# A change to a kernel

A Trainium2 kernel in raw Bass. Each change is traced through the code before it is run; then its result is given, and at the end why.

## The inputs

From the reference program:

~~~python
D_MODEL = 1024
BATCH = 1
SEQ = 256
DEPTH = 2
GRID_W = 64
CTX_LEN = 256
HEAD_DIM = 64
MIX_WIDTH = D_MODEL
A_HEADS = 6
A_KV = 2
A_WINDOW = 128
A_BLOCK = 128
B_HEADS = 4
B_KV = 2
B_BLOCK = 128
C_HEADS = 6
NA_KH = 8
NA_KW = 16
D_FF = 2816
ROPE_THETA = 10000.0
EPS = 1e-6
N_MOD = 9
NEG = -1e30
KV_WIDTHS = (A_KV, A_KV, B_KV, B_KV, C_HEADS, C_HEADS)
W_IN_COLS = MIX_WIDTH + sum(KV_WIDTHS) * HEAD_DIM
DEPTH_2 = 1
RWKV_HEADS = 8
RWKV_HEAD_DIM = 64
RWKV_DIM = RWKV_HEADS * RWKV_HEAD_DIM
RWKV_W_LORA = 64
RWKV_A_LORA = 64
RWKV_G_LORA = 128
RWKV_GN_EPS = 64e-5
MLA_HEADS = 8
MLA_Q_LORA = 256
MLA_KV_LORA = 128
MLA_NOPE_DIM = 64
MLA_ROPE_DIM = 32
MLA_V_DIM = 64
MLA_DIM = MLA_HEADS * MLA_V_DIM
ROPE_BASE = 10000.0
DIFF_HEADS = 4
DIFF_QK_DIM = 64
DIFF_V_DIM = 2 * DIFF_QK_DIM
DIFF_DIM = DIFF_HEADS * DIFF_V_DIM
REL_BUCKETS = 32
REL_MAX_DISTANCE = 128
CONV_WIDTH = 3
N_BRANCHES = 3
Q_BLOCK = 128
NORM_EPS = 1e-6
MLA_COLS = MLA_Q_LORA + MLA_KV_LORA + MLA_ROPE_DIM
def setup_inputs(seed=0):
    out = dict(first_inputs(seed))
    for name, value in second_inputs(seed + 1).items():
        if name != "x":
            out[name + "_2"] = value
    return out
def setup_inputs(seed=0):
    import zlib
    import numpy as np
    out = dict(_drawn_inputs(seed))
    spreads = {}
    factors = {'norm_ffn1': 8.0,
     'norm_mix': 8.0,
     'q_norm_glob': 8.0,
     'k_norm_glob': 8.0,
     'sink_win': 8.0,
     'rpb_nbr': 8.0,
     'norm_ffn2': 8.0,
     'b_gate_2': 2.699,
     'rwkv_w2_2': 38.654,
     'rwkv_a0_2': 5.447,
     'rwkv_k_k_2': 22.506,
     'rwkv_k_a_2': 3.374,
     'rwkv_ln_w_2': 16.006,
     'rwkv_ln_b_2': 36.051,
     'mla_q_norm_2': 8.0,
     'mla_kv_norm_2': 7.249,
     'diff_subln_2': 12.447,
     'ffn_conv_b_2': 13.861,
     'norm_ffn_2': 5.307}
    for name, (base, spread) in spreads.items():
        noise = np.random.default_rng([zlib.crc32(name.encode()), seed]).standard_normal(out[name].shape)
        drawn = base * np.exp(spread * noise) if base else spread * noise
        out[name] = jnp.asarray(drawn.astype(out[name].dtype))
    for name, factor in factors.items():
        out[name] = (out[name] * factor).astype(out[name].dtype)
    return out
~~~

## The kernel

This version passes the check below. Parts that the changes do not touch are left out, as marked.

~~~python
import numpy as np
import concourse.bass as bass
from concourse import mybir
from concourse.alu_op_type import AluOpType as ALU
F32 = mybir.dt.float32
F32R = mybir.dt.float32r
I32 = mybir.dt.int32
ACT = mybir.ActivationFunctionType
AX = mybir.AxisListType
P = 128
D = 1024
KC = D // P
S = 256
T = 2 * S
FF = 2816
FC = FF // P
L1 = 2
HD = 64
# ... lines 19 to 22 left out
NBR_ROWS = 4
NBR_COLS = 64
NBR_DR = 2 * NBR_ROWS - 1
RPB_W = 31
SKEW = 128
# ... lines 28 to 36 left out
APART = 16
LAMBDA_INIT = 0.8 - 0.6
# ... lines 39 to 57 left out
    base = {"win": 0, "glob": 6 * HD, "nbr": 10 * HD}
# ... lines 59 to 76 left out
        self.at, self.n = {}, 0
    def add(self, name, width):
        self.at[name] = self.n
# ... lines 80 to 110 left out
VC = vector_columns()
# ... lines 112 to 159 left out
    kc = np.arange(NBR_COLS)[None, :]
# ... lines 161 to 193 left out
def phases():
    out = []
    for l in range(L1):
        up = [k for k in range(1, FC) if k % UP_BODY or k >= FC - 4]
        down = range(0, 14, 2)
# ... lines 199 to 204 left out
    at = L1 * ADA_PANELS * P * ADA_TILES * P
    g, j = 0, ADA_FIRST
    for p in out:
        p.offset, p.first, p.first_ada = at, g, j
# ... lines 209 to 213 left out
PHASES, STREAM_SIZE = phases()
PHASE = {p.name: p for p in PHASES}
# ... lines 216 to 337 left out
class Engine:
    def __init__(self, nc, queue, name):
        self.q, self.sem, self.n, self.seen = queue, nc.alloc_semaphore(name), 0, {}
    def after(self, *marks):
        for m in marks:
            if m is None:
                continue
            if isinstance(m, list):
                self.after(*m)
                continue
            sem, value = m
            if self.seen.get(sem.name, 0) < value:
                self.q.wait_ge(sem, value)
                self.seen[sem.name] = value
    def do(self, instruction):
        self.n += 1
        instruction.then_inc(self.sem, 1)
        return (self.sem, self.n)
    def last(self):
        return (self.sem, self.n) if self.n else None
class Count:
    def __init__(self, base, step=0, reg=None):
        self.base, self.step, self.reg = base, step, reg
    def plus(self, n):
        v = self.base + n
        return v if self.reg is None else self.reg * self.step + v
    def of(self, table):
        v = table[self.base]
        return v if self.reg is None else self.reg * (table[self.base + self.step] - v) + v
    def static(self):
        return self.reg is None
    def times(self, n):
        return Count(self.base * n, self.step * n, self.reg)
class Stream:
    def __init__(self, nc, e, source, buffers):
        self.nc, self.e, self.source = nc, e, source
        self.raw, self.hi, self.lo = buffers
        self.s_raw = [nc.alloc_semaphore(f"panel_loaded_{i}") for i in range(2)]
        self.s_hi = nc.alloc_semaphore("weights_hi_done")
        self.s_lo = nc.alloc_semaphore("weights_lo_done")
        self.s_ada = nc.alloc_semaphore("ada_panel_multiplied")
        self.s_pe = nc.alloc_semaphore("panel_multiplied")
        self.s_ev = nc.alloc_semaphore("group_evacuated")
        self.groups = 0
        self.slot, self.there, self.before = {}, {}, {}
# ... lines 383 to 389 left out
        self.s_first = [nc.alloc_semaphore(f"first_ada_panel_loaded_{j}") for j in range(ADA_FIRST)]
        for kind in (self.slot, self.there, self.before):
            kind["ada"] = [None] * ADA_FIRST
        for ph in PHASES:
# ... lines 394 to 399 left out
        slot = self.slot[kind][n.base]
        before = self.before[kind][n.base]
# ... lines 402 to 404 left out
        at = k.times(size).plus(offset)
# ... lines 406 to 416 left out
        before = None
        for ph in PHASES:
# ... lines 419 to 444 left out
    def split(self, ph, j):
# ... lines 446 to 449 left out
        if not s.static() or s.base >= 2:
            a.wait_ge(self.s_pe, s.plus(-1))
        a.activation(self.hi[to][:, 0:n], raw[:, 0:n], ACT.Copy).then_inc(self.s_hi, 1)
        v.wait_ge(self.s_hi, s.plus(1))
        v.tensor_tensor(self.lo[to][:, 0:n], raw[:, 0:n], self.hi[to][:, 0:n].bitcast(F32),
                        ALU.subtract).then_inc(self.s_lo, 1)
    def split_piece(self, ph, k, piece):
        a, v = self.e.A, self.e.V
        g = ph.first + k
        slot, to, half = self.slot["own"][g], g % 2, ph.tiles * P // 2
        cols = slice(half * (piece // 2), half * (piece // 2) + half)
        if piece == 0:
            a.q.wait_ge(self.s_raw[slot], self.there["own"][g])
            if g >= 2:
                a.q.wait_ge(self.s_pe, g - 1)
            self.first_half = a.do(a.q.activation(self.hi[to][:, cols], self.raw[slot][:, cols], ACT.Copy))
        elif piece == 2:
            a.q.activation(self.hi[to][:, cols], self.raw[slot][:, cols], ACT.Copy).then_inc(self.s_hi, 1)
        else:
# ... lines 469 to 474 left out
            if piece == 3:
                r.then_inc(self.s_lo, 1)
# ... lines 477 to 479 left out
    def split_hi(self, ph, k, i):
        a, g, cols = self.e.A, ph.first + k, self.quarter(ph, i)
        slot, to = self.slot["own"][g], g % 2
        if i == 0:
            a.q.wait_ge(self.s_raw[slot], self.there["own"][g])
            a.q.wait_ge(self.s_pe, g - 1)
            self.hi_done = []
        r = a.q.activation(self.hi[to][:, cols], self.raw[slot][:, cols], ACT.Copy)
        if i == 3:
            r.then_inc(self.s_hi, 1)
        else:
            self.hi_done.append(a.do(r))
    def split_lo(self, ph, k, i):
        v, g, cols = self.e.V, ph.first + k, self.quarter(ph, i)
        slot, to = self.slot["own"][g], g % 2
# ... lines 495 to 500 left out
        if i == 3:
            r.then_inc(self.s_lo, 1)
    def run(self, name, multiply, evacuate, finish=None, ppg=1, loop=True, second=None, third=None, early=False, ahead=False, middle=None,
            split_first=False):
        ph = PHASE[name]
        k = PHASES.index(ph)
        after = PHASES[k + 1] if k + 1 < len(PHASES) else None
# ... lines 508 to 511 left out
        def group(m):
            par = (g0 + m.base) % 2
            G = Count(g0 + m.base, m.step, m.reg)
# ... lines 515 to 536 left out
            for part in range(ppg):
# ... lines 538 to 540 left out
                pe.wait_ge(self.s_lo, panel.plus(1))
                if part == 0 and (not G.static() or G.base >= 2):
                    pe.wait_ge(self.s_ev, G.plus(-1))
                multiply(par, part, panel.base % 2).then_inc(self.s_pe, 1)
# ... lines 545 to 555 left out
        step = ph.ada_below((2 + body) * ppg) - ph.ada_below(2 * ppg)
# ... lines 557 to 569 left out
        done = Count(ph.first + ph.n)
        if second:
            second(Count(m - 1), (g0 + m - 1) % 2)
            third(Count(m - 1), (g0 + m - 1) % 2)
        if ahead:
# ... lines 575 to 577 left out
        if second:
            second(Count(m), (g0 + m) % 2)
            third(Count(m), (g0 + m) % 2)
        if finish:
            finish(Count(m), (g0 + m) % 2, Count(g0 + m))
        self.groups += n_groups
def build(nc, ins, out):
    class e:
        pass
    e.T = Engine(nc, nc.tensor, "pe_done")
    e.A = Engine(nc, nc.scalar, "act_done")
    e.V = Engine(nc, nc.vector, "dve_done")
    e.G = Engine(nc, nc.gpsimd, "pool_done")
# ... lines 591 to 596 left out
    vec_2 = nc.alloc_sbuf_tensor_at("vec_2", [P, VC.n - VC.kept], F32, offset=c_row_at)
# ... lines 598 to 601 left out
    H_AT = (nc.sbuf_base + 31) // 32 * 32
    h = sb("h", [P, KC, T])
    u_hi = sb("u_hi", [P, KC, T], F32R)
    u_lo = sb("u_lo", [P, KC, T], F32R)
    u_one = (u_hi[:, :, APART:APART + S], u_lo[:, :, APART:APART + S])
    sb("gates_end", [P, APART])
    gates_h = nc.alloc_sbuf_tensor_at("gates_h", [P, KC, T], F32, offset=H_AT)[:, :, S:T]
# ... lines 609 to 614 stand in the diff
    mod = sb("mod", [P, 2, L1 * NMOD * KC])
    mod_a = sb("mod_a", [P, L1, 3, 2, KC])
    mod_g = sb("mod_g", [P, L1, 3, 2, KC])
    arena_size = FC * T * 4 * 2
    ARENA_AT = nc.sbuf_base + (H_AT - nc.sbuf_base) % 512
    sb("arena_gap", [P, (ARENA_AT - nc.sbuf_base) // 4])
    sb("arena", [P, arena_size // 4])
    bank_pairs = [nc.alloc_psum_tensor(f"bank{i}", [P, 1024], F32) for i in range(4)]
    banks = [bank_pairs[i // 2][:, 512 * (i % 2):512 * (i % 2) + 512] for i in range(8)]
# ... lines 624 to 629 left out
    def vcol(name, k=0, width=1):
        o = VC.at[name] + k
        if o >= VC.kept:
            return vec_2[:, o - VC.kept:o - VC.kept + width]
        return vec[:, o:o + width]
    class Arena:
        def __init__(self):
            self.at = 0
        def new(self, name, shape, dt=F32):
            size = int(np.prod(shape[1:])) * 4
            t = nc.alloc_sbuf_tensor_at(name, shape, dt, offset=ARENA_AT + self.at)
# ... lines 641 to 643 left out
    s_vec, s_const, s_tok = [nc.alloc_semaphore(n) for n in ("vectors_loaded", "constants_loaded", "tokens_loaded")]
    st = Stream(nc, e, ins["stream"], (raw, whi, wlo))
# ... lines 646 to 659 left out
    s_vec2 = nc.alloc_semaphore("vectors_2_loaded")
    s_rpb = nc.alloc_semaphore("rpb_moved")
    rows = L1 * 6 * NBR_DR
    skew = nc.dram_tensor("skew", [(NBR_COLS + 1) * rows * SKEW], F32, kind="Internal").ap()
# ... lines 664 to 667 left out
    s_rows = nc.alloc_semaphore("c_rows_loaded")
# ... lines 669 to 693 left out
    s_row = nc.alloc_semaphore("mod_rows_copied")
    s_fold = nc.alloc_semaphore("mod_rows_folded")
    s_mod = nc.alloc_semaphore("mod_biased")
    inv = sb("inv_norm", [P, 2, 2])
    diag = sb("inv_norm_diagonal", [P, T])
# ... lines 699 to 742 left out
    s_unread = nc.alloc_semaphore("unread_product_written")
    def ada_dots(j):
        slot = st.slot["ada"][j.base]
# ... lines 746 to 765 left out
    st.ada, st.rows = ada_dots, {("up1", 0): rows_first, ("up2", 0): rows_again}
# ... lines 767 to 792 left out
    s_sq = nc.alloc_semaphore("square_done")
    s_ss = nc.alloc_semaphore("square_added")
    sq_count = [0]
    act.after(loaded)
    last_square = [None, None]
    def add_square(c, n, count=None, weighted=None):
        k = count or Count(sq_count[0])
        par = k.base % 2
        if not k.static() or k.base >= 2:
            act.q.wait_ge(s_ss, k.plus(-1))
        src = h[:, c, 0:n]
        r = act.q.activation(prod[par][:, 0:n], src, ACT.Square)
        if weighted is not None:
            r = act.q.activation(prod[par][:, n:2 * n], src, ACT.Square, scale=weighted)
# ... lines 807 to 809 left out
        if not k.static() or k.base >= 1:
            dve.q.wait_ge(s_ss, k.plus(0))
        dve.q.tensor_tensor(ssq[:, 0:n], ssq[:, 0:n], prod[par][:, 0:n], ALU.add).then_inc(s_ss, 1)
        if count is None:
            sq_count[0] += 1
    def last_squares(n, marks, count=None, weighted=None, then=None):
        k = count or Count(sq_count[0])
        tmp = prod[k.base % 2]
        if then and weighted is None:
            st.split_hi(PHASE[then], 1, 0)
        act.q.wait_ge(s_ss, k.plus(-1))
        squared = []
        for part, mark in enumerate(marks):
            src = h[:, KC - 1, part * S:(part + 1) * S]
            act.after(mark)
            if weighted is not None:
                weighted_done = act.do(act.q.activation(tmp[:, S:2 * S], src, ACT.Square, scale=weighted))
            squared.append(act.do(act.q.activation(tmp[:, part * S:(part + 1) * S], src, ACT.Square)))
        if weighted is not None:
            squared.append(weighted_done)
            if then:
                st.split_hi(PHASE[then], 1, 0)
        last_square[:] = tmp, squared
    for c in range(KC - 1):
        add_square(c, T)
# ... lines 835 to 841 stand in the diff
            for t in range(2):
                both = twice and x == 1
                m = pe.q.matmul(banks[4 + x][:, t:t + 1], src[:, x * S + t * P:x * S + (t + 1) * P], cst("ones", 1),
                                start=start and t == 0, stop=stop and t == 1 and not both)
                if both:
                    m = pe.q.matmul(banks[5][:, t:t + 1], src[:, t * P:(t + 1) * P], cst("eps", 1),
                                    start=False, stop=stop and t == 1)
            return m
        pe.after((s_ss, sq_count[0]), loaded)
        for x in parts:
            sums(x, ssq, True, False)
        if then:
            st.split_lo(PHASE[then], 1, 0)
        for x in parts:
            pe.after(*(squared if x == 1 and twice else [squared[x]]))
            act.after(pe.do(sums(x, tmp, False, True)))
            r = act.do(act.q.activation(inv[:, x, :], banks[4 + x][:, 0:2], ACT.Sqrt, scale=1.0 / D,
                                        bias=cst("eps_squared" if x == 1 and twice else "eps", 1)))
            dve.after(r)
            dve.after(dve.do(dve.q.reciprocal(inv[:, x, :], inv[:, x, :])))
            r = dve.do(dve.q.tensor_tensor(
                diag[:, x * S:(x + 1) * S].rearrange("p (t q) -> p t q", q=P),
# ... lines 864 to 869 stand in the diff
            marks[x] = pe.do(pe.q.matmul(banks[4 + x][:, 0:S], cst("ones"), diag[:, x * S:(x + 1) * S], start=True, stop=True))
        if then:
            st.split_hi(PHASE[then], 1, 1)
        return marks
    scaled = [None, None]
    def clear_squares(n):
        z = dve.do(dve.q.memset(ssq[:, 0:n], 0.0))
# ... lines 877 to 880 left out
    def norm(streams, coeff, then, twice=False, rd=None):
        rd = rd or norm_scale(streams * S, twice, then)
        scale_bank = [banks[5 if twice else 4], banks[5]]
        ph = PHASE[then] if then else None
        dve.after(mods_ready[0])
        act.after(mods_ready[0])
        ready = [None] * KC
        free = [None, None]
        narrow = 1 if streams == 2 else 2
        to_hi, to_lo = (u_hi, u_lo) if streams == 2 else u_one
        groups = [[(c, s) for s in range(streams)] for c in range(narrow)]
        groups += [[(c, 0), (c, 1)] for c in range(1, KC)] if streams == 2 else [[(c, 0), (c + 1, 0)] for c in range(2, KC, 2)]
# ... lines 893 to 896 left out
        def wide(t, g):
            return by_two(t[:, g[0][0], 0:T]) if streams == 2 else t[:, g[0][0]:g[1][0] + 1, 0:S]
        def multiplied(g, par, slim):
            if slim:
                for i, (c, s) in enumerate(g):
                    dve.after(rd[1 if twice else s], free[par])
                    mark = dve.do(dve.q.scalar_tensor_tensor(
# ... lines 904 to 919 left out
        def narrow_lo(g, par, done):
            for i, (c, s) in enumerate(g):
                dve.after(done[i])
                B = coeff(c, s)[1]
                src, high = sil[par][:, i * S:i * S + S], to_hi[columns(c, s)].bitcast(F32)
# ... lines 925 to 940 left out
        before = None
        for x, g in enumerate(groups):
            par, slim = x % 2, x < narrow or (streams == 2 and x % 3 == 0)
            marks = list(multiplied(g, par, slim))
# ... lines 945 to 961 left out
    def three(dst, w, x, start, stop):
        pe.q.matmul(dst, w[0], x[0], start=start, stop=False)
        pe.q.matmul(dst, w[0], x[1], start=False, stop=False)
        return pe.q.matmul(dst, w[1], x[0], start=False, stop=stop)
    def pair_products(par, slot, x, n, ready=None):
        if ready is None:
            for b in range(2):
                for kc in range(KC):
                    r = three(banks[2 * par + b][:, 0:n], tile_of(slot, b * KC + kc), chunk_of(x, kc, 0, n),
                              kc == 0, kc == KC - 1)
            return r
        for kc in range(KC):
            pe.after(ready[kc])
            for b in range(2):
                r = three(banks[2 * par + b][:, 0:n], tile_of(slot, b * KC + kc), chunk_of(x, kc, 0, n),
                          kc == 0, kc == KC - 1)
        return r
    def tile_of(slot, t, width=P):
        return (whi[slot][:, t * P:t * P + width], wlo[slot][:, t * P:t * P + width])
    def chunk_of(pair, c, lo, hi):
        return (pair[0][:, c, lo:hi], pair[1][:, c, lo:hi])
    u = (u_hi, u_lo)
    s_sil = nc.alloc_semaphore("gate_activated")
    s_hh = nc.alloc_semaphore("hidden_hi_done")
    s_hl = nc.alloc_semaphore("hidden_lo_done")
    hidden_count = [0]
    far = Arena()
    hidden = [far.new(f"hidden_{n}", [P, FC, T], F32R) for n in ("hi", "lo")]
    far.at = 4 * APART
    hidden_s = [far.new(f"hidden_x_{n}", [P, FC, S], F32R) for n in ("hi", "lo")]
    def at(m):
        return m.plus(0)
    def finish_hidden(n, dst, sq0):
        def finish(m, par, G):
            k = Count(sq0 + m.base, m.step, m.reg)
            act.q.wait_ge(st.s_ev, G.plus(1))
            act.q.activation(dst[0][:, at(m), 0:n], prod[par][:, 0:n], ACT.Copy).then_inc(s_hh, 1)
            dve.q.wait_ge(s_hh, k.plus(1))
            dve.q.tensor_tensor(dst[1][:, at(m), 0:n], prod[par][:, 0:n],
                                dst[0][:, at(m), 0:n].bitcast(F32), ALU.subtract).then_inc(s_hl, 1)
        return finish
    def gate_up(name, n, ready, x, hidden):
        h0 = hidden_count[0]
        first = [ready]
        def multiply(par, part, slot):
            return pair_products(par, slot, x, n, first.pop() if first else None)
        def evacuate(m, par, G, done):
            k = Count(h0 + m.base, m.step, m.reg)
            act.q.wait_ge(st.s_pe, at(done))
            if not G.static() or G.base >= 2:
                act.q.wait_ge(st.s_ev, G.plus(-1))
            act.q.activation(sil[par][:, 0:n], banks[2 * par][:, 0:n], ACT.Silu).then_inc(s_sil, 1)
            dve.q.wait_ge(s_sil, k.plus(1))
            if not k.static() or k.base >= 2:
                dve.q.wait_ge(s_hh, k.plus(-1))
            dve.q.tensor_tensor(prod[par][:, 0:n], sil[par][:, 0:n], banks[2 * par + 1][:, 0:n],
# ... lines 1018 to 1025 stand in the diff
                kc = part * 11 + t
                if kc == FC - 1:
                    pe.after((s_hl, hidden_count[0]))
                r = three(banks[2 * par][:, 0:n], tile_of(slot, t), chunk_of(hidden, kc, 0, n),
                          kc == 0, kc == FC - 1)
            return r
        def evacuate(m, par, G, done):
            dve.q.wait_ge(st.s_pe, at(done))
            k = Count(q0 + m.base, m.step, m.reg)
# ... lines 1035 to 1041 stand in the diff
            k = Count(q0 + m.base, m.step, m.reg)
            weighted = vec[:, bass.ds(m.plus(VC.at[weight]), 1)] if weight else None
            if m.static() and m.base == KC - 2:
# ... lines 1045 to 1050 stand in the diff
        for s in range(n // S):
            lo, hi = s * S, (s + 1) * S
            r = dve.q.scalar_tensor_tensor(out=h[:, m, lo:hi], in0=bank[:, lo:hi], scalar=gate(s),
                                           in1=h[:, m, lo:hi], op0=ALU.mult, op1=ALU.add)
        return r
    def residual_parts(m, bank, n, gate, G):
        marks = []
        for s in range(n // S):
            lo, hi = s * S, (s + 1) * S
            r = dve.q.scalar_tensor_tensor(out=h[:, m, lo:hi], in0=bank[:, lo:hi], scalar=gate(s),
                                           in1=h[:, m, lo:hi], op0=ALU.mult, op1=ALU.add)
            if hi == n and G is not None:
                r.then_inc(st.s_ev, 1)
                marks.append((st.s_ev, G.plus(1)))
            else:
                marks.append(dve.do(r))
        return marks
    def mod_gate(l, n):
        def gate(m, s):
            if m.static():
                return mod_g[:, l, n, s, m.base:m.base + 1]
            return mod_g[:, l, n, s, bass.ds(m.plus(0), 1)]
        return gate
    top = Arena()
    top.at = arena_size - MAP_BYTES
# ... lines 1076 to 1078 left out
    step = top.new("bucket_step", [P, 3 * P])
# ... lines 1080 to 1082 left out
    top.at = arena_size - MAP_BYTES
    prow = top.new("pos_row", [P, S], I32)
    def bias_map():
        s_pos = nc.alloc_semaphore("positions_loaded")
# ... lines 1087 to 1122 left out
    for l in range(L1):
        last = l == L1 - 1
        ready = norm(2, mod_coeff(l, 0), ("up1", l)) if l else norm(2, mod_coeff(l, 0), None, rd=first_scale)
# ... lines 1126 to 1137 left out
        ready = norm(2, mod_coeff(l, 1), ("in", l))
# ... lines 1139 to 1158 left out
        s_tab = nc.alloc_semaphore(f"tables_loaded{l}")
        pool.q.dma_start(tab[:, :], ins["const"][:, CC.kept:CC.at["causal"]]).then_inc(s_tab, 16)
        tab_ready = (s_tab, 16)
        s_nbr = nc.alloc_semaphore(f"nbr_bias_loaded{l}")
# ... lines 1163 to 1167 left out
        for half in range(2):
            for hh in range(6):
                o = (l * 6 + hh) * NBR_DR * SKEW + NBR_COLS - 1
                src = skew[o:o + NBR_COLS * pitch].rearrange("(c n) -> c n", n=pitch)[:, 0:NBR_DR * SKEW]
                src = src.rearrange("c (r j) -> c r j", j=SKEW)[:, :, 0:NBR_COLS]
                dst = nbr[64 * half:64 * half + 64, hh, half:half + NBR_DR, :]
                pool.q.dma_start(dst, src).then_inc(s_nbr, 16)
# ... lines 1175 to 1205 left out
        def in_tile(i):
# ... lines 1207 to 1209 left out
            if i % 2 == 0:
                pe.q.wait_ge(st.s_lo, g + 1)
            step = 2 if n == T else 4
            for kc in range(KC):
                r = three(bank[:, 0:n], tile_of(g % 2, (i % 2) * KC + kc), chunk_of(u, kc, 0, n), kc == 0, kc == KC - 1)
                if kc == KC - 1 and i % 2 == 1:
                    r.then_inc(st.s_pe, 1)
# ... lines 1217 to 1227 left out
            waiting.append(tile_out(kind, c, n, j, bank, (st.s_pe, g + 1) if i % 2 else half_done))
        def first_tiles():
            n = [q_cols(kind) for kind, _ in IN_TILES[0:2]]
            places = [next_bank() for _ in n]
            pe.q.wait_ge(st.s_lo, in_first + 1)
            for kc in range(KC):
                pe.after(ready[kc])
                first = three(places[0][1][:, 0:n[0]], tile_of(in_first % 2, kc), chunk_of(u, kc, 0, n[0]), kc == 0, kc == KC - 1)
                if kc == KC - 1:
                    half_done = pe.do(first)
                second = three(places[1][1][:, 0:n[1]], tile_of(in_first % 2, KC + kc), chunk_of(u, kc, 0, n[1]),
                               kc == 0, kc == KC - 1)
            second.then_inc(st.s_pe, 1)
            yield KC * 0.69 * (n[0] + n[1]) / T
            for i, done in enumerate((half_done, (st.s_pe, in_first + 1))):
                waiting.append(tile_out(*IN_TILES[i], n[i], *places[i], done))
            flush()
        def tile_out(kind, c, n, j, bank, done):
            def evacuate():
# ... lines 1247 to 1249 left out
                elif (kind, c) in squares:
                    gain, t = ("q_gain", qT) if kind == "q" else ("k_gain", kT)
# ... lines 1252 to 1261 left out
        def v_turn(c):
# ... lines 1263 to 1273 left out
            waiting.append(evacuate)
        def head_sums():
# ... lines 1276 to 1300 left out
            waiting.append(evacuate)
        def key_norm():
# ... lines 1303 to 1312 left out
            waiting.append(evacuate)
        turned = {}
        def turn(kind, c):
# ... lines 1316 to 1329 left out
            waiting.append(evacuate)
# ... lines 1331 to 1337 left out
        def out_tile(i):
# ... lines 1339 to 1341 left out
            if i % 4 == 0:
                pe.q.wait_ge(st.s_lo, g + 1)
            step = 2 if qn == T else 4
            for k in range(4):
# ... lines 1346 to 1348 left out
                if k == 3 and i % 4 == 3:
                    r.then_inc(st.s_pe, 1)
# ... lines 1351 to 1370 left out
            waiting.append(evacuate)
        waiting = []
        def flush():
            while waiting:
                waiting.pop(0)()
# ... lines 1376 to 1406 left out
        ahead, all_heads_left = [0.0], [False]
# ... lines 1408 to 1419 left out
        marks = [dict() for _ in units]
# ... lines 1421 to 1434 left out
        def exponentials(i):
# ... lines 1436 to 1445 left out
            if stream == 0 and kind == "nbr":
                dve.after(prepared["nbr"])
                first = NBR_DR - NBR_ROWS - 2 * qt
# ... lines 1449 to 1454 left out
            scale = [1.0, 1.0]
# ... lines 1456 to 1460 left out
            if kind == "glob":
# ... lines 1462 to 1464 left out
                scale = [rms[:, o + s:o + s + 1] for s in range(2)]
            act.after(mx, marks[i - 3]["transposed"] if i >= 3 else None)
            for s in range(2):
                m["exp"] = act.do(act.q.activation(pbuf[k][:, s, 0:nk], b[:, s, 0:nk], ACT.Exp, bias=stat[:, k, 0, s:s + 1],
                                                   scale=scale[s], accum_out=stat[:, k, 1, s:s + 1]))
# ... lines 1470 to 1482 left out
                m["norm"] = dve.do(dve.q.tensor_scalar(pb, pb, stat[:, k, 3, s:s + 1], None, ALU.mult))
        copied = [None]
        def transposes(i, s):
# ... lines 1486 to 1498 left out
            dst = ptb[quad % 2][:, s, :, qt * P:(qt + 1) * P] if not stream else ptb[quad % 2][:, :, 0:nt, qt * P:(qt + 1) * P]
            src = banks[4][:, :].rearrange("p (t q) -> p t q", q=P) if not stream else \
# ... lines 1501 to 1517 left out
        def split_y(i):
# ... lines 1519 to 1523 left out
            hi = act.do(act.q.activation(y_hi[:, c, col], banks[5][:, 0:S], ACT.Copy))
# ... lines 1525 to 1553 left out
        if l == 0:
            pool.after((st.s_pe, PHASE[("out", l)].first + PHASE[("out", l)].n))
            pool.q.dma_start(c_ctx_row[:, :], ins["c_rows"][:, 1, :]).then_inc(s_rows, 16)
        streams = 1 if last else 2
        ready = norm(streams, mod_coeff(l, 2), ("up2", l))
        hid = hidden_s if last else hidden
        gate_up(("up2", l), streams * S, ready, u if streams == 2 else u_one, hid)
        if l == 0:
            mod_gates(0, 2)
            mod_scales(1, 0)
# ... lines 1564 to 1571 stand in the diff
        dve.after(*rd)
        return [dve.do(dve.q.scalar_tensor_tensor(out=h[:, c, 0:S], in0=h[:, c, 0:S], scalar=vcol(gain, c),
                                                  in1=banks[4][:, 0:S], op0=ALU.mult, op1=ALU.mult))
                for c in chunks]
# ... lines 1576 to 1582 stand in the diff
    ar = Arena()
    AR = ar.new("decayed_kk_r", [P, 4, NCH, 2, CH])
    tab = ar.new("tables_2", [P, CC.n - CC.at["causal"]])
    tables[0], tables[1] = tab, CC.at["causal"]
    common_at = ar.at
    s_tab2, s_wag, s_row_pos = [nc.alloc_semaphore(n) for n in ("tables_2_loaded", "w_a_g_loaded", "pos_row_loaded")]
    tab2_ready, wag_ready, pr_ready = (s_tab2, 16), (s_wag, 16), (s_row_pos, 16)
# ... lines 1590 to 1594 left out
    first = []
    def pair_multiply(par, part, slot):
        return pair_products(par, slot, u_one, S, first.pop() if first else None)
# ... lines 1598 to 1600 left out
    mix = ar.new("mixed", [P, 14, S])
# ... lines 1602 to 1613 left out
    ar.at = CP_at
    wag = ar.new("w_a_g", [P, 1024])
    shift = [nc.alloc_sbuf_tensor_at(f"shifted{i}", [P, S + 1], F32, offset=ARENA_AT + CP_at + 8192 + 2048 * i)
# ... lines 1617 to 1621 left out
    def place(name, shape, at_, dt=F32):
        return nc.alloc_sbuf_tensor_at(name, shape, dt, offset=ARENA_AT + at_)
# ... lines 1624 to 1627 left out
    assert ar.at <= prow_at and CP_at + 8192 + 2048 * 4 <= prow_at
    lamt, lam = [sb(n_, [P, w_]) for n_, w_ in (("lambda_products", 2 * HD), ("lambda", 4))]
    rest_mu = sb("one_less_mu", [P, 14])
    zs = [dve.do(dve.q.memset(shift[i][:, 0:1], 0.0)) for i in range(4)]
    zs.append(dve.do(dve.q.tensor_scalar(rest_mu[:, :], vcol("mu", 0, 14), -1.0, 1.0, ALU.mult, ALU.add)))
    dve.after(*zs)
    act.after(*zs)
# ... lines 1635 to 1640 stand in the diff
    cq, ckv = gates_at(12, 2), gates_at(14, 1)[:, 0, :]
    rp = slice(64, 96)
    krr = gates_at(15, 2)
    gates_free = {c: None for c in range(17, 24)}
    def vd(t, hh):
# ... lines 1646 to 1652 stand in the diff
        g = PHASE[name].first + k
        slot, b = g % 2, q // 2
        if q == 0:
# ... lines 1656 to 1672 stand in the diff
        name, k = side_list[n]
        act.q.wait_ge(st.s_pe, PHASE[name].first + k + 1)
        if name == "rwkv_in":
            for b in range(2):
# ... lines 1677 to 1684 stand in the diff
                else:
                    r.then_inc(s_side, 1)
                    dve.after(copied, (s_side, n + 1))
                mixed[c] = dve.do(dve.q.scalar_tensor_tensor(out=mix[:, c, :], in0=buf[:, 0:S], scalar=vcol("mu", c),
                                                             in1=mix[:, c, :], op0=ALU.mult, op1=ALU.add))
            return
        if name == "diff_in":
            if k >= 4:
                r = act.q.activation(gates_at(2 * k, 2),
                                     banks[6 + n % 2][:, :].rearrange("p (t c) -> p t c", t=2), ACT.Copy)
            else:
                dst, c = (qd, 2 * k) if k < 2 else (kd, 2 * k - 4)
                for b in range(2):
                    r = act.q.activation(dst[:, c + b, :], side_target(n, b), ACT.Copy,
                                         scale=HD ** -0.5 if k < 2 else 1.0)
        elif name == "mla_in" and k == 0:
            for b in range(2):
                r = act.q.activation(cq[:, b, :], side_target(n, b), ACT.Copy)
        elif name == "mla_in":
            act.q.activation(ckv[:, :], side_target(n, 0), ACT.Copy)
            for x in range(2):
                r = act.q.activation(krr[rp, x, :], side_target(n, 1)[64 + 32 * x:96 + 32 * x, :], ACT.Copy)
        else:
            for b in range(2):
                c = 2 * GATE_ORDER[k] + b
                act.after(gates_free[c])
                r = act.q.activation(gates_at(c, 1)[:, 0, :], side_target(n, b), ACT.Identity, bias=vcol("b_gate_2", c))
# ... lines 1712 to 1813 left out
    grown = act.do(act.q.activation(dec[:, :, :].rearrange("p c (k t) -> p (c k) t", k=NCH), passed, ACT.Exp,
                                    scale=float(np.exp(-0.5))))
# ... lines 1816 to 1900 left out
    def part(t, c, k, hp):
# ... lines 1902 to 1917 left out
    for i, src in enumerate((aa, mix)):
# ... lines 1919 to 1945 left out
    for i, (src, dst) in enumerate(((aa[:, :, :], betaT[:, :, :]), (K_, kapT), (V_, vT[:, :, :]))):
# ... lines 1947 to 2020 left out
    s_small = nc.alloc_semaphore("uq_ukv_loaded")
# ... lines 2022 to 2173 left out
    Q = place("mla_q", [P, MH, S], q_at)
# ... lines 2175 to 2289 left out
    def mla_inputs():
# ... lines 2291 to 2304 left out
        for hh in range(MH):
# ... lines 2306 to 2313 left out
            copied = act.do(act.q.activation(Q[0:64, hh, :], bank[0:64, 0:S], ACT.Copy))
            if hh % 2 == 0:
                copied = key_copied = act.do(act.q.activation(K2[0:64, hh, :], bank[0:64, S:2 * S], ACT.Copy))
# ... lines 2317 to 2328 left out
    def diff_norm():
# ... lines 2330 to 2332 left out
        gain = dve.do(dve.q.tensor_scalar(lam[:, 0:1], vcol("subln"), 1.0 - LAMBDA_INIT, None, ALU.mult))
# ... lines 2334 to 2404 left out
    s_br = nc.alloc_semaphore("branch_merged")
    def branch_multiply(par, part, slot):
        for b in (0, 2, 1):
            if b == 1 and mla_ends:
                pe.after(mla_ends.pop())
            for kc in range(4):
                r = three(banks[4 + 2 * par + b // 2][:, (b % 2) * S:(b % 2 + 1) * S], tile_of(slot, b * 4 + kc),
                          chunk_of((o_hi[b], o_lo[b]), kc, 0, S), kc == 0, kc == 3)
        return r
    by_branch = gates_u.rearrange("p (b c) t -> p b c t", b=2)
    s_gate = nc.alloc_semaphore("gate_activated_2")
    def branch_evac(m, par, G, done):
# ... lines 2417 to 2419 left out
        dve.q.wait_ge(st.s_pe, at(done))
        dve.q.wait_ge(s_gate, c + 1)
        k = Count(4 * m.base, 4 * m.step, m.reg)
        if not m.static() or m.base >= 2:
# ... lines 2424 to 2431 left out
        dve.q.tensor_tensor(prod[par][:, 0:S], prod[par][:, 0:S], sil[par][:, S:2 * S], ALU.add).then_inc(st.s_ev, 1)
    h0 = hidden_count[0]
    st.run("branch", branch_multiply, branch_evac, finish_hidden(S, u_one, h0), loop=False, ahead=True)
    first.append([(s_hl, hidden_count[0] + c + 1) for c in range(KC)])
    hidden_count[0] += KC
    def wo_evac(m, par, G, done):
        dve.q.wait_ge(st.s_pe, at(done))
        added = dve.do(residual(2 * m.base, banks[2 * par], S, lambda s: 1.0))
        residual(2 * m.base + 1, banks[2 * par + 1], S, lambda s: 1.0).then_inc(st.s_ev, 1)
        act.after(added)
        add_square(2 * m.base, S)
# ... lines 2443 to 2454 stand in the diff
    hid2 = [nc.alloc_sbuf_tensor_at(f"hid2_{i}", [P, FC, S], F32R, offset=ARENA_AT + 4 * APART + 22528 * i) for i in range(2)]
    act.after(*over)
    dve.after(*over)
    zs = [dve.do(dve.q.memset(cu[i][:, :, 0:2], 0.0)) for i in range(2)]
    dve.after(*zs)
# ... lines 2460 to 2466 stand in the diff
        return vec_2[:, o:o + 1] if m.static() else vec_2[:, bass.ds(m.reg * m.step + o, 1)]
    def up_evac(m, par, G, done):
        act.q.wait_ge(st.s_pe, at(done))
# ... lines 2470 to 2479 stand in the diff
        for tap in (1, 0):
            for b in range(2):
                if tap == 0:
                    dve.q.wait_ge(s_tap, m.times(4).plus(1 + b))
                dve.q.scalar_tensor_tensor(out=cv[par][:, b, :], in0=cu[par][:, b, tap:tap + S],
                                           scalar=vdyn(("conv_w", tap), m, b), in1=cv[par][:, b, :],
                                           op0=ALU.mult, op1=ALU.add).then_inc(s_tap, 1)
    def up_product(m, par):
        act.q.wait_ge(s_tap, m.times(4).plus(3))
        act.q.activation(sil[par][:, 0:S], cv[par][:, 0, :], ACT.Silu).then_inc(s_cs, 1)
        dve.q.wait_ge(s_cs, m.plus(1))
        dve.q.wait_ge(s_tap, m.times(4).plus(4))
        if not m.static() or m.base >= 2:
            dve.q.wait_ge(s_hh, Count(h0 + m.base, m.step, m.reg).plus(-1))
        dve.q.tensor_tensor(prod[par][:, 0:S], sil[par][:, 0:S], cv[par][:, 1, :], ALU.mult).then_inc(s_cp, 1)
    def up_hidden(m, par):
        k = Count(h0 + m.base, m.step, m.reg)
        act.q.wait_ge(s_cp, m.plus(1))
        act.q.activation(hid2[0][:, at(m), :], prod[par][:, 0:S], ACT.Copy).then_inc(s_hh, 1)
        dve.q.wait_ge(s_hh, k.plus(1))
# ... lines 2500 to 2506 stand in the diff
    def down2_multiply(par, part, slot):
        for t in range(11):
            kc = part * 11 + t
            if kc >= FC - 2:
                pe.after((s_hl, hidden_count[0] - FC + 1 + kc))
            r = three(banks[2 * par][:, 0:S], tile_of(slot, t), chunk_of(hid2, kc, 0, S), kc == 0, kc == FC - 1)
        return r
    def down2_evac(m, par, G, done):
        dve.q.wait_ge(st.s_pe, at(done))
        residual(at(m), banks[2 * par], S, lambda s: 1.0).then_inc(st.s_ev, 1)
        k = Count(q0 + m.base, m.step, m.reg)
        if m.static() and m.base == KC - 1:
            last_squares(S, [(st.s_ev, G.plus(1))], k)
            return
    def down2_square(m, par, G):
        if m.static() and m.base == KC - 2:
            root_table()
        act.q.wait_ge(st.s_ev, G.plus(1))
        add_square(at(m), S, count=Count(q0 + m.base, m.step, m.reg))
    st.run("down_2", down2_multiply, down2_evac, ppg=2, early=True, middle=down2_square)
    sq_count[0] += KC - 1
    y = scaled_rows("norm_final_2", norm_scale(S)[0:1])
    st.load_rest(second_block_tables)
    s_out = nc.alloc_semaphore("result_stored")
# ... lines 2531 to 2547 left out
~~~

## The check

Each version is built for the chip and then run in the instruction-level simulator with its race detector on. The run must end, and the outputs must be finite and agree with the reference within bounds. A version can fail by a data race, a semaphore race, a deadlock, NaN or inf, wrong values, a read of memory that it has not written, or a refusal by the build. The simulator fills memory that was never written with NaN and refuses most reads of bytes that still belong to an earlier tile.

## Change 1, to the kernel above

~~~diff
--- before.py
+++ after.py
@@ -609,6 +609,9 @@
     gates_u = nc.alloc_sbuf_tensor_at("gates_u", [P, 2 * KC, T], F32, offset=H_AT + KC * T * 4 + 4 * (S + APART))[:, :, 0:S]
     def gates_at(c, n):
         return gates_h[:, c:c + n, :] if c < KC else gates_u[:, c - KC:c - KC + n, :]
+    u_raw = [nc.alloc_sbuf_tensor_at(f"u_raw_{n}", [P, KC, T], F32R,
+                                     offset=H_AT + KC * T * 4 * (1 + i) + 4 * (S + APART))[:, :, 0:S]
+             for i, n in enumerate(("hi", "lo"))]
     sil = [sb(f"sil{i}", [P, T]) for i in range(2)]
     prod = [sb(f"prod{i}", [P, T]) for i in range(2)]
     ssq = sb("ssq", [P, T])
@@ -835,7 +838,36 @@
     last_squares(T, [(s_tok, 16)] * 2)
     ada_panels_first(0, ADA_PART + 1)
     split_u = {}
-    def norm_scale(n, twice=False, then=None):
+    s_raw_hi = nc.alloc_semaphore("raw_chunk_hi_done")
+    s_raw_lo = nc.alloc_semaphore("raw_chunk_lo_done")
+    raw_count = [0]
+    factor = diag[:, S:T]
+    def raw_chunk(c, gain, k):
+        act.q.activation(u_raw[0][:, c, :], h[:, c, 0:S], ACT.Copy, scale=gain).then_inc(s_raw_hi, 1)
+        dve.q.wait_ge(s_raw_hi, k.plus(1))
+        dve.q.scalar_tensor_tensor(out=u_raw[1][:, c, :], in0=h[:, c, 0:S], scalar=gain,
+                                   in1=u_raw[0][:, c, :].bitcast(F32), op0=ALU.mult, op1=ALU.subtract).then_inc(s_raw_lo, 1)
+    def first_on_raw(then, dst, freed):
+        ph, r0 = PHASE[then], raw_count[0]
+        raw_count[0] += KC
+        def chunk(kc):
+            pe.q.wait_ge(s_raw_lo, r0 + kc + 1)
+            for b in range(2):
+                r = three(dst[b][:, 0:S], tile_of(ph.first % 2, b * KC + kc), chunk_of(u_raw, kc, 0, S), kc == 0, kc == KC - 1)
+            return r
+        def early():
+            pe.q.wait_ge(st.s_lo, ph.first + 1)
+            pe.q.wait_ge(st.s_ev, freed)
+            for kc in range(3):
+                chunk(kc)
+        def late():
+            for kc in range(3, KC - 1):
+                chunk(kc)
+        return early, late, lambda: chunk(KC - 1)
+    def copy_factor(mark, bank):
+        act.after(mark)
+        return act.do(act.q.activation(factor, bank[:, 0:S], ACT.Copy))
+    def norm_scale(n, twice=False, then=None, late=None):
         parts = (1, 0) if twice else range(n // S)
         tmp, squared = last_square
         def sums(x, src, start, stop):
@@ -864,6 +896,8 @@
                 cst("ident").rearrange("p (o q) -> p o q", o=1).to_broadcast([P, 2, P]),
                 inv[:, x, :].rearrange("p (t o) -> p t o", o=1).to_broadcast([P, 2, P]), ALU.mult))
             scaled[x] = r
+        if late:
+            late()
         marks = [None, None]
         for x in parts:
             pe.after(scaled[x])
@@ -1018,8 +1052,8 @@
                                 ALU.mult).then_inc(st.s_ev, 1)
         st.run(name, multiply, evacuate, finish_hidden(n, hidden, h0), early=name != ("up1", 0), ahead=True)
         hidden_count[0] += FC
-    def down(name, n, gates, hidden, then, weight=None):
-        q0 = sq_count[0]
+    def down(name, n, gates, hidden, then, weight=None, raw_gains=None):
+        q0, r0 = sq_count[0], raw_count[0]
         pe.after((s_hl, hidden_count[0] - 1))
         def multiply(par, part, slot):
             for t in range(11):
@@ -1035,7 +1069,10 @@
             weighted = vec[:, bass.ds(m.plus(VC.at[weight]), 1)] if weight else None
             if m.static() and m.base == KC - 1:
                 marks = residual_parts(at(m), banks[2 * par], n, lambda s: gates(m, s), G)
-                last_squares(n, marks, k, weighted, then)
+                last_squares(n, marks, k, weighted, None if raw_gains is not None else then)
+                if raw_gains is not None:
+                    raw_chunk(KC - 1, raw_gains[:, KC - 1:KC], Count(r0 + KC - 1))
+                    st.split_hi(PHASE[then], 1, 0)
                 return
             residual(at(m), banks[2 * par], n, lambda s: gates(m, s)).then_inc(st.s_ev, 1)
         def square(m, par, G):
@@ -1045,6 +1082,8 @@
                 root_table()
             act.q.wait_ge(st.s_ev, G.plus(1))
             add_square(at(m), n, count=k, weighted=weighted)
+            if raw_gains is not None:
+                raw_chunk(at(m), raw_gains[:, bass.ds(m.plus(0), 1)], Count(r0 + m.base, m.step, m.reg))
         st.run(name, multiply, evacuate, ppg=2, early=True, middle=square)
         sq_count[0] += KC - 1
     def residual(m, bank, n, gate, off=0):
@@ -1564,8 +1603,11 @@
             mod_gates(1, 0)
         if last:
             both_gains = sb("both_gains", [P, KC])
-            dve.do(dve.q.tensor_tensor(both_gains[:, :], vcol("norm_final", 0, KC), vcol("norm_mix_2", 0, KC), ALU.mult))
-        down(("down2", l), streams * S, mod_gate(l, 2), hid, "rwkv_in" if last else ("up1", 1), "norm_final" if last else None)
+            gains_done = dve.do(dve.q.tensor_tensor(both_gains[:, :], vcol("norm_final", 0, KC), vcol("norm_mix_2", 0, KC), ALU.mult))
+            dve.after(gains_done)
+            act.after(gains_done)
+        down(("down2", l), streams * S, mod_gate(l, 2), hid, "rwkv_in" if last else ("up1", 1), "norm_final" if last else None,
+             both_gains if last else None)
         if l == 0:
             mod_scales(1, 1)
     def scaled_rows(gain, rd, chunks=range(KC)):
@@ -1576,7 +1618,12 @@
     for engine in (pe, act, dve):
         engine.after((s_vec2, 16))
     hidden_free = (st.s_pe, PHASE[("down2", L1 - 1)].first + 16)
-    ready = norm(1, lambda c, s: (both_gains[:, c:c + 1], None), "rwkv_in", twice=True)
+    raw_bank = 2 * (st.groups % 2)
+    early, late, side_first = first_on_raw("rwkv_in", banks[raw_bank:raw_bank + 2], st.groups - 1)
+    early()
+    rd = norm_scale(S, True, "rwkv_in", late)
+    factor_ready = copy_factor(rd[1], banks[5])
+    ready = norm(1, lambda c, s: (both_gains[:, c:c + 1], None), "rwkv_in", twice=True, rd=rd)
     dve.after((st.s_ev, st.groups))
     act.after((st.s_ev, st.groups))
     pe.after((st.s_ev, st.groups))
@@ -1635,6 +1682,7 @@
     half_cols = cst("half_ones").rearrange("p (a b) -> p a b", b=64)[:, :, 0]
     side_list = [("rwkv_in", k) for k in range(7)] + [("diff_in", k) for k in range(6)] + \
                 [("mla_in", k) for k in range(2)] + [("gate_in", k) for k in range(12)]
+    RAW_PANELS = 2
     s_side = nc.alloc_semaphore("side_panel_evacuated")
     mixed, side_at, side_quarters = {}, [0], [0]
     qd, kd = gates_at(0, 4), gates_at(4, 4)
@@ -1646,7 +1694,7 @@
         return gates_at(8 + 2 * (hh // 2) + t, 1)[:, 0, (hh % 2) * P:(hh % 2 + 1) * P]
     def side_target(n, b):
         if n == 0:
-            return banks[2 + b][:, 0:S]
+            return banks[raw_bank + b][:, 0:S]
         return banks[6 + n % 2][:, b * S:(b + 1) * S]
     def side_quarter(n, q):
         name, k = side_list[n]
@@ -1656,17 +1704,17 @@
             pe.q.wait_ge(st.s_lo, g + 1)
             if n >= 3:
                 pe.q.wait_ge(s_side, n - 1)
-        if n == 0:
-            for kc in range(2 * q, 2 * q + 2):
-                pe.after(ready[kc])
-                for b in range(2):
-                    r = three(side_target(0, b), tile_of(slot, b * KC + kc), chunk_of(u_one, kc, 0, S), kc == 0, kc == KC - 1)
+        if n == 0 and q == 3:
+            r = side_first()
+        x = u_raw if n < RAW_PANELS else u_one
+        if n >= RAW_PANELS and q == 0 and n == RAW_PANELS:
+            pe.after(*ready)
         for kc in range(4 * (q % 2), 4 * (q % 2) + 4) if n else ():
             if name == "diff_in" and k >= 4:
                 w = (whi[slot][:, kc * 256:(kc + 1) * 256], wlo[slot][:, kc * 256:(kc + 1) * 256])
                 r = three(side_target(n, b), chunk_of(u_one, kc, b * P, b * P + P), w, kc == 0, kc == KC - 1)
             else:
-                r = three(side_target(n, b), tile_of(slot, b * KC + kc), chunk_of(u_one, kc, 0, S), kc == 0, kc == KC - 1)
+                r = three(side_target(n, b), tile_of(slot, b * KC + kc), chunk_of(x, kc, 0, S), kc == 0, kc == KC - 1)
         if q == 3:
             r.then_inc(st.s_pe, 1)
     def side_evac(n):
@@ -1677,8 +1725,15 @@
                 c = RWKV_ORDER[2 * k + b]
                 buf = shift[(2 * k + b) % 4]
                 act.after(mixed.get(RWKV_ORDER[2 * k + b - 4]) if k >= 2 else None)
-                copied = act.do(act.q.activation(buf[:, 1:S + 1], side_target(n, b), ACT.Copy))
-                r = act.q.activation(mix[:, c, :], side_target(n, b), ACT.Copy, scale=rest_mu[:, c:c + 1])
+                if n < RAW_PANELS:
+                    dve.q.wait_ge(st.s_pe, PHASE[name].first + k + 1)
+                    dve.after(factor_ready)
+                    copied = dve.do(dve.q.tensor_tensor(buf[:, 1:S + 1], side_target(n, b), factor, ALU.mult))
+                    act.after(copied)
+                else:
+                    copied = act.do(act.q.activation(buf[:, 1:S + 1], side_target(n, b), ACT.Copy))
+                r = act.q.activation(mix[:, c, :], buf[:, 1:S + 1] if n < RAW_PANELS else side_target(n, b), ACT.Copy,
+                                     scale=rest_mu[:, c:c + 1])
                 if b == 0:
                     scaled = act.do(r)
                     dve.after(copied, scaled)
@@ -2443,12 +2498,21 @@
         if m.base == KC // 2 - 3:
             root_table()
         if m.base == KC // 2 - 1:
-            last_squares(S, [(st.s_ev, G.plus(1))], then="up_2")
+            last_squares(S, [(st.s_ev, G.plus(1))])
         else:
             act.q.wait_ge(st.s_ev, G.plus(1))
             add_square(2 * m.base + 1, S)
+        for c in (2 * m.base, 2 * m.base + 1):
+            raw_chunk(c, vcol("norm_ffn_2", c), Count(raw_count[0] + c))
+        if m.base == KC // 2 - 1:
+            st.split_hi(PHASE["up_2"], 1, 0)
     st.run("w_o", pair_multiply, wo_evac, early=True, split_first=True)
-    ready = norm(1, lambda c, s: (vcol("norm_ffn_2", c), None), "up_2")
+    par = st.groups % 2
+    early, late, up_first = first_on_raw("up_2", banks[2 * par:2 * par + 2], st.groups - 1)
+    early()
+    rd = norm_scale(S, False, "up_2", late)
+    factor_ready = copy_factor(rd[0], banks[4])
+    ready = norm(1, lambda c, s: (vcol("norm_ffn_2", c), None), "up_2", rd=rd)
     over = [pe.last(), act.last(), (st.s_pe, st.panels_done("w_o"))]
     cu = [nc.alloc_sbuf_tensor_at(f"conv_in{i}", [P, 2, S + 2], F32, offset=ARENA_AT + 49152 + 8192 * i) for i in range(2)]
     cv = [nc.alloc_sbuf_tensor_at(f"conv_out{i}", [P, 2, S], F32, offset=ARENA_AT + 49152 + 4096 + 8192 * i) for i in range(2)]
@@ -2460,7 +2524,12 @@
     s_cu, s_cv, s_tap, s_cs, s_cp = [nc.alloc_semaphore(n) for n in (
         "conv_in_copied", "conv_last_tap", "conv_tap", "conv_gate_activated", "conv_product")]
     h0 = hidden_count[0]
-    first.append(ready)
+    up_calls = [ready, None]
+    def up_multiply(par, part, slot):
+        if len(up_calls) == 2:
+            up_calls.pop()
+            return up_first()
+        return pair_products(par, slot, u_one, S, up_calls.pop() if up_calls else None)
     def vdyn(name, m, b):
         o = VC.at[name] + b * FC + m.base
         o -= VC.kept
@@ -2470,10 +2539,18 @@
         if not m.static() or m.base >= 2:
             act.q.wait_ge(s_tap, m.times(4).plus(-4))
             act.q.wait_ge(s_cp, m.plus(-1))
+        first_panel = m.static() and m.base == 0
+        if first_panel:
+            dve.q.wait_ge(st.s_pe, at(done))
+            dve.after(factor_ready)
         for b in range(2):
-            act.q.activation(cu[par][:, b, 2:S + 2], banks[2 * par + b][:, 0:S], ACT.Copy)
+            if first_panel:
+                act.after(dve.do(dve.q.tensor_tensor(cu[par][:, b, 2:S + 2], banks[2 * par + b][:, 0:S], factor, ALU.mult)))
+            else:
+                act.q.activation(cu[par][:, b, 2:S + 2], banks[2 * par + b][:, 0:S], ACT.Copy)
         for b in range(2):
-            r = act.q.activation(cv[par][:, b, :], banks[2 * par + b][:, 0:S], ACT.Identity,
+            src = cu[par][:, b, 2:S + 2] if first_panel else banks[2 * par + b][:, 0:S]
+            r = act.q.activation(cv[par][:, b, :], src, ACT.Identity,
                                  scale=vdyn(("conv_w", 2), m, b), bias=vdyn("conv_b", m, b))
         r.then_inc(st.s_ev, 1)
         dve.q.wait_ge(st.s_ev, G.plus(1))
@@ -2500,7 +2577,7 @@
         dve.q.tensor_tensor(hid2[1][:, at(m), :], prod[par][:, 0:S], hid2[0][:, at(m), :].bitcast(F32),
                             ALU.subtract).then_inc(s_hl, 1)
     root_table(ACT.Silu)
-    st.run("up_2", pair_multiply, up_evac, second=up_product, third=up_hidden, early=True, ahead=True, split_first=True)
+    st.run("up_2", up_multiply, up_evac, second=up_product, third=up_hidden, early=True, ahead=True, split_first=True)
     hidden_count[0] += FC
     pe.after((s_hl, hidden_count[0] - 2))
     q0 = sq_count[0]
~~~

### Trace

1. Hunks in order.
   - `u_raw`: two [P,KC,S] F32R views over `u_hi`/`u_lo` memory.
   - Semaphores `s_raw_hi`/`s_raw_lo`, `factor = diag[:, S:T]`, and helpers `raw_chunk`, `first_on_raw`, `copy_factor`.
   - `norm_scale` gains `late`, called before its broadcast matmuls.
   - `down` calls `raw_chunk` in `square` and after the last squares, and `split_hi(...,1,0)` moves behind it.
   - `gains_done` is waited on.
   - rwkv entry: `raw_bank`, `early()`, factor copy from bank 5.
   - Side panels 0 and 1 read `u_raw`; panel 0 moves to `raw_bank`; their evacuation multiplies by `factor` on VectorE.
   - w_o makes raw chunks; up_2 panel 0 uses them in `up_multiply` and `up_evac`.

2. Does `u_raw` overlap `u_one`? A row is T*4 = 2048 bytes. `u_one` takes columns 16..271. `u_raw[0]` starts 4*(256+16) = 1088 bytes in, so it covers columns 272..527, that is 272..511 plus columns 0..15 of the next row. Row 7 of hi spills into `u_lo` row 0, columns 0..15. Row 7 of lo spills into `gates_end`, 16 words. Disjoint, so w_o reading `u_one` during raw writes is safe.

3. `gates_u` has the same base: its rows 0..7 are `u_raw[0]` and rows 8..15 are `u_raw[1]`. When do gates get written against raw reads? The first such writer is `diff_in` k=4 (n=11), `gates_at(8,2)`. That evacuation waits on `st.s_pe` for its own panel. MATMULs complete in program order, so panels 0 and 1 are past. In w_o, `raw_chunk` overwrites gates whose last printed reader is the branch phase. ScalarE first passes `act.after(added)` or `s_ev`, set by VectorE after the branch work. Ordered.

4. Counts for the first use: r0 = 0. `square` runs for m = 0..6, matching `sq_count[0] += KC - 1`. With m=0, hi goes to 1 and VectorE waits for 1; a middle trip m=3 waits for 4; m=6 waits for 7; the last static call uses Count(7) and waits for 8. `first_on_raw` then sets the count to 8. In w_o, `Count(raw_count[0] + c)` gives 9..16, and r0 = 8 there. Both agree.

5. Does the VectorE lo read `h` stale, since VectorE itself wrote it? In `square`, ScalarE waits `s_ev >= G+1`, writes hi, and VectorE waits for hi: the wait chain covers the same-engine read. In the last call the marks from `residual_parts` are waited on in `last_squares` before raw 7. In w_o, m=3: `added` covers chunk 6 and `s_ev` chunk 7. The gains: `dve.after(gains_done)` and `act.after(gains_done)` stand before `down`.

6. `early()` and PSUM. By the run's numbering the next group has parity `st.groups % 2`. Group groups-2 used the same pair, and its evacuation makes `s_ev` = groups-1, which is `freed`. Norm sums and broadcasts use banks 4 and 5, so the open accumulation in banks 0..3 is not cleared by their start flags. Chunks 0..2, then 3..6, then 7 cover the eight, with start at 0 and stop at 7.

7. Can `early()` deadlock on `s_lo >= ph.first + 1`? The split of panel first+1 was already begun in the previous phase's last call, and it shares the running `s_hi` counter, so panel first is split before it; its exact lines are left out. Raw lo 0..7 is queued on VectorE before `norm_scale` is. ScalarE's `s_ss` wait in `last_squares` is met by an add already queued ahead. No cycle.

8. Moved `split_hi`: i=0 waits `s_pe >= g-1` with g = first+1, so all panels before panel first are multiplied. `split_lo(...,1,0)` inside `norm_scale` is issued after it in both places. In w_o the first quarter now follows the raw chunks, still ahead of `norm_scale`.

9. `factor`: in the twice case `diag[:, S:T]` is read by the x=1 matmul, whose mark is `rd[1]`, and `copy_factor` waits for it. In the second use only x=0 is formed, so `diag[:, 0:S]` is written, and the ScalarE write of the upper half comes long after the side panels. Values: raw holds h*gain, and the broadcast scale per token commutes with the channel contraction, so multiplying the product afterwards gives the normalised product. Bank 5 is the combined scale that `norm` uses for twice.

10. A question on banks 4/5: `copy_factor` has ScalarE read bank 5 after `rd[1]`, and `norm` has VectorE wait on the same mark and, by `scale_bank`, read bank 5. No printed line orders the two reads. The Trainium skill's PSUM page counts ScalarE-read against VectorE-read on one bank and quadrant as a collision on the chip. Neither writes, so there is no ordinary race; whether the detector counts a read pair is not shown. The second use repeats this on bank 4. It remains an open risk.

11. Side panels. n=0: q 0..2 issue nothing (`if n else ()`), q=3 sets r to chunk 7 and increments `s_pe`. n=1 reads `u_raw`, complete since chunk 7 waited `s_raw_lo` = 8. n=2 waits `ready` once at q=0; later panels follow on the same engine. Evacuation: VectorE waits `s_pe` and `factor_ready` and writes `buf[:, 1:257]`; ScalarE waits `copied` and reads `buf`. Panels 0 and 1 use buffers 0..3 once each, so no reuse. `s_side` fires after ScalarE, which had waited for VectorE's bank reads. Whether left-out code uses banks 0/1 before panel 0 is evacuated is not printed; the rwkv work needs `mix`, which comes from these panels.

12. up_2: `up_calls` goes [ready, None], then [ready] (call 0 returns `up_first()`), then [] (call 1 waits `ready`), and afterwards None. G.par equals `par`. `up_evac` m=0: VectorE writes `cu` with both halves waited for by ScalarE, then ScalarE reads `cu` for `cv` and raises `s_ev`; bank reuse follows both reads. Columns 0..1 come from the memset. `cu` lies in the arena, and VectorE passed `over` before it.

13. Operand legality: Copy with a [P,1] scale is used already for `rest_mu`; the bitcast of an F32R view and dynamic `bass.ds` scalars occur elsewhere. New VectorE products have one PSUM input and an SBUF `factor`. The dynamic row index on the sliced view `u_raw` is a plain middle-dimension step of 512 elements.

14. Weighing: addresses, counts, parities and values close. The riskiest new access is the PE read of `u_raw` before the norm, closed by `pe.q.wait_ge(s_raw_lo, r0 + kc + 1)`. The unordered read pair in bank 5 is the one remaining doubt, with no write in it. The forecast is a pass.

Verdict before the run: it passes the check (chance of passing: 77 in 100).

### Result

The version failed with a data race.

~~~text
PsumBankConflict: PSUM bank conflict (core 0): Activation READ(bank2) and the earlier DVE READ(bank2) both use PSUM bank 5, partitions 0-31, and nothing orders them: the earlier instruction is DVE instruction #1384 and engine Activation is only synchronized with DVE instructions through #1380.
Prior Instruction I-11507 : DVE TensorScalarPtr out=[dt.float32@sil1_set:[[512, 128], [1, 256]]] in=[dt.float32@h_set+512:[[4096, 128], [1, 256]], dt.float32@both_gains_set+1:[[8, 128], [1, 1]], dt.float32@bank2_set+512:[[1024, 128], [1, 256]]] op0=AluOpType.mult reverse0=False op1=AluOpType.mult reverse1=False apply_transpose=False is_tensor_scalar_addr=False is_scalar_tensor_tensor=True is_tensor_tensor_scan=False negate_second_output=False  update:S[dve_done]++1
Current Instruction I-11502 : ACT Activation wait:S[pe_done]>=247 out=[dt.float32@inv_norm_diagonal_set+256:[[512, 128], [1, 256]]] in=[dt.float32@bank2_set+512:[[1024, 128], [1, 256]], 0, 1, 0] func=ActivationFunctionType.Copy  update:S[act_done]++1
~~~

## Trying a fix

Step 10 found it: the Activation read of `bank2`, bank 5, is `copy_factor`; DVE #1384, I-11507, is the product by `both_gains` in `norm`. Activation knows DVE only through #1380. VectorE must wait for the copy, inside the helper, so that the bank 4 use is mended too.

~~~diff
--- before.py
+++ after.py
@@ -867,5 +867,7 @@
     def copy_factor(mark, bank):
         act.after(mark)
-        return act.do(act.q.activation(factor, bank[:, 0:S], ACT.Copy))
+        copied = act.do(act.q.activation(factor, bank[:, 0:S], ACT.Copy))
+        dve.after(copied)
+        return copied
     def norm_scale(n, twice=False, then=None, late=None):
         parts = (1, 0) if twice else range(n // S)
~~~

VectorE's reads in `norm` now follow the ScalarE copy through `act_done`, in both uses. The copy waits only for the broadcast matmul, whose VectorE inputs are queued before the new wait, so no cycle shows. Later TensorE writes that wait for these VectorE reads also follow the copy. The remaining risk is a second fault hidden by the first, such as left-out code touching `raw_bank` before panel 0 is evacuated. A pass is more likely than not. Chance of passing: 77 in 100.

The patched version passed the check.

The run confirms that the wait in `copy_factor` removes the reported conflict and that no further fault that the check finds was hidden behind it; the patched version was not run on a chip. The patch cures the fault at both calls. The bank 4 half was not tested alone. It gives up the overlap of the ScalarE copy with the VectorE products of `norm`, and some order between the two is needed, because both read the same bank.

## Why change 1 failed

The rule comes from the PSUM page of the Trainium skill: two engines must not access one bank and quadrant at once, read against read included. A shared wait on the producing matmul does not order its two readers. Before the change there was no ScalarE copy of the broadcast scale here to meet VectorE's reads. A chip could be harmed too: where such reads overlap in time, the page measures `PSUM_COLLISION`, mostly with wrong data for the readers.

The trace in hindsight. Step 10 found the exact pair, then discounted it: "Neither writes, so there is no ordinary race; whether the detector counts a read pair is not shown." That let the absence of a write lower the weight of the conflict. The result reports the read pair as a data race, and the page that the step itself cites calls it a collision on the chip.

Step 14 repeated the fault with "the one remaining doubt, with no write in it" and forecast a pass. The printed lines sufficed: `act.after(mark)` in `copy_factor` against `dve.after(rd[1 if twice else s], free[par])`, with no edge between ScalarE and VectorE.

The second use on bank 4, also named in step 10, has the same missing edge. The recounts of raw chunks in step 4, of the `u_raw` offsets in step 2 and of the group parity in step 6 hold.

To carry over. When a change adds an access to a PSUM bank by a second engine, check that it is ordered with every access of the other engines to that bank and quadrant, and not merely with the matmul that wrote the data. Even two reads conflict on trn2 when they come from two engines and overlap in time.
